# A change to a kernel

A Trainium2 kernel in raw Bass. Each change is traced through the code before it is run; then its result is given, and at the end why.

## The inputs

From the reference program:

~~~python
D_MODEL = 1024
BATCH = 1
SEQ = 1024
DEPTH = 1
CHUNK = 64
Q_BLOCK = 128
HEAD_DIM = 64
N_HEADS_FOX = 8
N_HEADS_DSA = 8
IDX_HEADS = 8
IDX_DIM = 64
TOPK_MAX = 256
ROPE_THETA = 10000.0
N_GROUPS = 4
EXPERTS_PER_GROUP = 8
N_EXPERTS = N_GROUPS * EXPERTS_PER_GROUP
TOP_K_INNER = 2
D_EXPERT = 512
EPS = 1e-6
W_FOX = N_HEADS_FOX * HEAD_DIM
W_DSA = N_HEADS_DSA * HEAD_DIM
IN_SPLITS = (W_FOX, W_FOX, W_FOX, N_HEADS_FOX,
             W_DSA, HEAD_DIM, HEAD_DIM,
             IDX_HEADS * IDX_DIM, IDX_DIM, IDX_HEADS,
             D_MODEL, D_MODEL)
IN_COLS = 3 * W_FOX + N_HEADS_FOX + W_DSA + 2 * HEAD_DIM + IDX_HEADS * IDX_DIM + IDX_DIM + IDX_HEADS + 2 * D_MODEL
POOL_WINDOWS = (2, 4, 8, 16)
POOL_GROUPS = len(POOL_WINDOWS)
POOL_WIDTH = D_MODEL // 2
POOL_GROUP_DIM = POOL_WIDTH // POOL_GROUPS
RNN_WIDTH = D_MODEL
RNN_HEADS = 16
RNN_HEAD_DIM = RNN_WIDTH // RNN_HEADS
RNN_CONV = 4
LRU_C = 8.0
D_FF = 3 * D_MODEL
FFN_CONV = 3
PLE_DIM = 256
N_BRANCH = 2
def setup_inputs(seed=0):
    out = dict(first_inputs(seed))
    for name, value in second_inputs(seed + 1).items():
        if name != "x":
            out[name + "_2"] = value
    return out
def setup_inputs(seed=0):
    import zlib
    import numpy as np
    out = dict(_drawn_inputs(seed))
    spreads = {}
    factors = {'norm1_g': 4.293,
     'b_gate': 8.0,
     'qn_fox': 8.0,
     'kn_fox': 8.0,
     'qn_dsa': 8.0,
     'kn_dsa': 8.0,
     'router_b_grp': 33.189,
     'router_b_exp': 30.842,
     'b_rg_gates_2': 21.748,
     'ffn_conv_b_2': 5.176,
     'g_ple_gate_2': 8.0,
     'g_ple_post_2': 3.818,
     'norm2_g': 3.838,
     'g_mix_pre_2': 2.877,
     'g_mix_post_2': 3.319,
     'pool_scale_2': 3.786,
     'g_ffn_post_2': 3.512}
    for name, (base, spread) in spreads.items():
        noise = np.random.default_rng([zlib.crc32(name.encode()), seed]).standard_normal(out[name].shape)
        drawn = base * np.exp(spread * noise) if base else spread * noise
        out[name] = __import__('jax').numpy.asarray(drawn.astype(out[name].dtype))
    for name, factor in factors.items():
        out[name] = (out[name] * factor).astype(out[name].dtype)
    return out
~~~

## The kernel

This version passes the check below. Parts that the changes do not touch are left out, as marked.

~~~python
from contextlib import ExitStack
import numpy as np
import concourse.bass as bass
from concourse import mybir
F32 = mybir.dt.float32
F32R = mybir.dt.float32r
BF16 = mybir.dt.bfloat16
I32 = mybir.dt.int32
ACT = mybir.ActivationFunctionType
ALU = mybir.AluOpType
AX = mybir.AxisListType
ds = bass.ds
P = 128
D = 1024
T = 1024
KD = D // P
NB = T // P
HALF = 512
# ... lines 19 to 21 left out
EPS = 1e-6
SCALE = HD ** -0.5
NEG = -1e30
N_GRP, N_EXP, PER_GRP = 4, 32, 8
FE = 512
# ... lines 27 to 29 left out
SLOTS = (2 * T + N_EXP * (P - 1)) // P
FAR = 3e38
ROUND = 1.5 * 2.0 ** 23
# ... lines 33 to 74 left out
N0 = {}
_at = 0
for _name, _n in ITEMS:
    N0[_name] = _at
# ... lines 79 to 83 left out
def program(nc, A, out):
    alloc = nc.alloc_sbuf_tensor_at
    sems, suffix = {}, ""
    def S(name):
        if name not in sems:
            sems[name] = nc.alloc_semaphore(name=name + suffix)
        return sems[name]
# ... lines 91 to 100 left out
    o_bh, o_bl, o_c = o_b, o_b + 32768, o_b + 65536
    o_t = place(16384)
# ... lines 103 to 105 left out
    Ah = alloc("Ah", [P, KD, T], F32R, offset=o_ah)
    Al = alloc("Al", [P, KD, T], F32R, offset=o_al)
    Bh = alloc("Bh", [P, KD, T], F32R, offset=o_bh)
    Bl = alloc("Bl", [P, KD, T], F32R, offset=o_bl)
    C = alloc("C", [P, KD, T], F32, offset=o_c)
    TT = alloc("TT", [P, 4, T], F32, offset=o_t)
    def small(name, shape, dt=F32):
        n = int(np.prod(shape[1:])) * (2 if dt == BF16 else 4)
        return alloc(name, shape, dt, offset=place((n + 31) // 32 * 32))
    ident = small("ident", [P, P])
    identb = small("identb", [P, P], BF16)
    causb = small("causb", [P, P], BF16)
    meanD = small("meanD", [P, P])
# ... lines 119 to 122 left out
    MOD = small("MOD", [P, 48])
    cact = small("cact", [P, 2, 8])
    gm = small("gm", [P, 2, 8])
    fb = small("fb", [P, NH])
    eps = small("eps", [P, 1])
# ... lines 128 to 152 left out
    FZ = alloc("FZ", [P, 6, NB, NH], F32, offset=o_b + 16384)
# ... lines 154 to 156 left out
    IK = alloc("IK", [P, T], F32, offset=o_b + 24576)
    nFb = [alloc(f"nFb{h}", [P, T], F32, offset=o_ah + 4096 * h) for h in range(4)]
    Pb = [alloc(f"Pb{i}", [P, T], F32, offset=(o_ah + 16384 if i < 2 else o_al - 8192) + 4096 * i) for i in range(6)]
# ... lines 160 to 169 stand in the diff
    rT = R("rT", [P, NB, N_EXP], 2560)
    rO1 = R("rO1", [P, NB, N_EXP], 3584)
# ... lines 172 to 192 stand in the diff
    IDC = small("IDC", [P, 1], I32)
    sp8 = small("sp8", [P, 3, KD])
    pfix = small("pfix", [P, 4, 16])
    IDD = small("IDD", [P, 1], I32)
    IW = small("IW", [P, NB, 8])
    assert at <= 229344, at
    PIECES, UPS = 12, 8
# ... lines 200 to 202 left out
    Xs = alloc("Xs", [P, D], F32, offset=o_t)
# ... lines 204 to 225 left out
    acc = [nc.alloc_psum_tensor(f"acc{i}", [P, T], F32) for i in range(2)]
    XX = nc.alloc_psum_tensor("XX", [P, T], F32)
    X = [XX[:, i * HALF:(i + 1) * HALF] for i in range(2)]
    Y = nc.alloc_psum_tensor("Y", [P, T], F32)
    dram = lambda name, shape, dt=F32: nc.dram_tensor(name, shape, dt).ap()
    x0T = dram("x0T", [D, T])
    gates1 = dram("gates1", [2 * D, T])
# ... lines 233 to 239 stand in the diff
    x3T = dram("x3T", [D, T])
    x4T = dram("x4T", [D, T])
    tiles = lambda t: t.rearrange("(m p) n -> p m n", p=P)
    w_land = [S("w_land0"), S("w_land1")]
    w_lo, w_used = S("w_lo"), S("w_used")
    acc_free = [S("acc_free0"), S("acc_free1")]
# ... lines 246 to 249 left out
    WOUT = A["w_out"][0].rearrange("(k p) n -> p k n", p=P)
# ... lines 251 to 266 left out
    block = stage.enter_context(nc.Block())
    chains = {}
    def chain(e, name):
        if name not in chains:
            chains[name] = Chain(e, S(f"{name}_step"))
        chains[name].e = e
        return chains[name]
    taken = [0, 0]
    def take(r):
        taken[r] += 1
        return taken[r] - 1 or None
    def product_run(pe, n0, n, ih, il, k=KD, k0=0):
        with pe.Fori(0, n // 2) as i:
            for r in range(2):
                product(pe, n0 + 2 * i + r, r, ih, il, k, k0, free=i + taken[r])
        taken[0] += n // 2
        taken[1] += n // 2
    def load(sp, n, r, src, k=KD, m=P, first=False, part=0):
        if not first:
            sp.wait_ge(w_lo, n - 1)
        sp.dma_start(wraw[:, r, 0:k, part:part + m], src).then_inc(w_land[r], 16)
    def load_run(sp, n0, n, src_of, k=KD):
        with sp.Fori(0, n // 2) as i:
            for r in range(2):
                load(sp, n0 + 2 * i + r, r, src_of(2 * i + r), k)
    def split(pool, n, r, land, k=KD, m=P, first=False):
        ch = chain(pool, "pool")
# ... lines 294 to 301 left out
        ch = chain(pool, "pool")
# ... lines 303 to 307 left out
    def product(pe, n, r, ih, il, k=KD, k0=0, m=P, free=None, ready=None, after=None, ahead=None):
# ... lines 309 to 311 left out
        for j in range(k):
# ... lines 313 to 316 left out
            for h in range(2):
                o = acc[r][0:m, h * HALF:(h + 1) * HALF]
                cols = slice(h * HALF, (h + 1) * HALF)
# ... lines 320 to 342 left out
        ch = chain(pool, "pool")
# ... lines 344 to 351 left out
        ch(pool.affine_select(out=causb[:], in_=causb[:], compare_op=ALU.is_ge, fill=NEG, base=0,
                              pattern=[[-1, P]], channel_multiplier=1))
        ch(pool.affine_select(out=strict[:], in_=strict[:], compare_op=ALU.is_gt, fill=0.0, base=0,
                              pattern=[[1, P]], channel_multiplier=-1))
# ... lines 356 to 397 left out
        ch = chain(act, "act")
# ... lines 399 to 408 left out
        ch = chain(dve, "dve")
# ... lines 410 to 423 left out
    LN_EXP = "natural_log_exp_and_others"
    def mean_square(tag, src, tmp, wait, summed=0, on_pe=False):
# ... lines 426 to 437 left out
        def _(pe):
            if not on_pe:
                pe.wait_ge(S(tag + "_sum"), KD)
            for m in range(KD if on_pe else 1):
                if on_pe:
                    pe.wait_ge(S(tag + "_sq"), m + 1)
                add_mean(pe, tmp[:, m % 2 if on_pe else 2, :], m == 0, m == KD - 1 or not on_pe,
                         tag + ("_sum" if on_pe else "_mean"))
# ... lines 446 to 462 left out
        ch = chain(act, "act")
        act.wait_ge(S(mean_done[0]), mean_done[1])
        ch(act.activation(r, Y[:], ACT.Ln, bias=eps[:]))
        ch(act.activation(r, r, ACT.Exp, scale=-0.5))
# ... lines 467 to 472 left out
    def split_rows(tag, m, act=None, dve=None, gain=None):
        if act is not None:
            act.activation(Ah[:, m, :], C[:, m, :], ACT.Copy, scale=gain(m)).then_inc(S(tag + "_hi"), 1)
        if dve is not None:
            dve.wait_ge(S(tag + "_hi"), m + 1)
            dve.scalar_tensor_tensor(Al[:, m, :], C[:, m, :], gain(m), Ah[:, m, :].bitcast(F32), ALU.mult, ALU.subtract)\
               .then_inc(S(tag + "_lo"), 1)
    def normed(tag, src, rstd, gain, shift, dh, dl, wait, keep=False):
# ... lines 481 to 516 left out
    def _(pe):
        for q in range(2):
            ada_columns(pe, TT[:, 2 + q, :], X[1][:, (1 - q) * 8:(1 - q) * 8 + 8], q + 1)
# ... lines 520 to 578 left out
    def _(pool):
        for n in range(Q0 + 12):
            split(pool, n, n % 2, landed[n], m=HD + 16 if n == 5 else P, first=n < 2)
# ... lines 582 to 652 left out
        ch = chain(act, "act")
# ... lines 654 to 776 left out
        ch = chain(dve, "dve")
# ... lines 778 to 799 left out
        z, e, l, t, fz, before = (FZ[:, k, :, :] for k in (0, 1, 2, 3, 4, 5))
# ... lines 801 to 979 left out
        ch = chain(dve, "dve")
# ... lines 981 to 1023 left out
    def _(act):
        ch = chain(act, "act")
        def exps(s):
            w = SCW[units[s // 2][2]]
            act.wait_ge(S("s_max"), s + 1)
            act.activation(Pb[s % 6][:, 0:w], Pb[s % 6][:, 0:w], ACT.Exp, bias=nmax(s), scale=-1.0,
                           accum_out=psum(s)).then_inc(S("exps"), 1)
        def turned(s):
            if s >= 4:
                act.wait_ge(S("pv"), s // 2 - 1)
            for i, (c, n) in enumerate(groups[s]):
                g = g0[s] + i
                act.wait_ge(S("p_turned"), g + 1)
                act.activation(PT[s % 4][:, c:c + n, :], X[g % 2][:, 0:n * P].rearrange("p (a b) -> p a b", b=P),
                               ACT.Copy).then_inc(S("pt_ready"), 1)
        def out_of_bank(u):
            kind, j, b = units[u]
            act.wait_ge(S("pv"), u + 1)
            cols = slice((b - 3) * P, (b + 1) * P)
            dst = OF if kind == "fox" else OD
            act.activation(dst[:, j, cols], Y[:, cols], ACT.Copy).then_inc(S("o_out"), 1)
# ... lines 1045 to 1057 left out
        for j in range(8):
            src = OF if j < 4 else OD
            act.activation(Ah[:, j, :], src[:, j % 4, :], ACT.Copy).then_inc(S("o_hi"), 1)
    @block.vector
    def _(dve):
        ch = chain(dve, "dve")
        for j in range(8):
            dve.wait_ge(S("o_hi"), 8 if j == 4 else j + 1)
            src = OF if j < 4 else OD
            ch(dve.tensor_tensor(Al[:, j, :], src[:, j % 4, :], Ah[:, j, :].bitcast(F32), ALU.subtract))
            dve.sem_inc(S("o_lo"), 1)
    @block.sync
    def _(sp):
# ... lines 1071 to 1074 left out
        def gate_pair(m, r):
            for g in range(2):
                sp.dma_start(TT[:, 2 * r + g, :], gates1[ds(m * P + g * D, P), :]).then_inc(S(f"gate_in{r}"), 16)
# ... lines 1078 to 1082 left out
        with sp.Fori(1, 4) as i:
            for r in range(2):
                weights(2 * i + r)
# ... lines 1086 to 1096 stand in the diff
            product(pe, N0["proj"] + r, r, Ah, Al, 4, 4 * r, free=take(r), ready=(S("o_lo"), 4 * r))
        with pe.Fori(0, 7) as m:
            for r in range(2):
# ... lines 1100 to 1108 stand in the diff
        with dve.Fori(0, 4) as i:
            ch.enter(i, 8)
            for r in range(2):
                m = 2 * i + r
                dve.wait_ge(S(f"gate_in{r}"), i * 32 + 32)
                for g in range(2):
                    dve.wait_ge(w_used, 2 * m + N0["proj"] + g + 1)
                    ch(dve.tensor_tensor(TT[:, 2 * r + g, :], TT[:, 2 * r + g, :], acc[g][:], ALU.mult))
                    dve.sem_inc(acc_free[g], 1)
                ch(dve.tensor_tensor(TT[:, 2 * r, :], TT[:, 2 * r, :], TT[:, 2 * r + 1, :], ALU.add))
                dve.sem_inc(S("merge_sum"), 1)
                dve.wait_ge(S("merge_hi"), m + 1)
# ... lines 1121 to 1126 stand in the diff
            ch(dve.scalar_tensor_tensor(C[:, m, :], acc[m % 2][:], MOD[:, 16 + m:17 + m], C[:, m, :],
# ... lines 1128 to 1133 stand in the diff
        with act.Fori(0, 4) as i:
            for r in range(2):
# ... lines 1136 to 1208 stand in the diff
            if b < NB:
                last = pe.matmul(o, strict[:], rOb[:, b, :], start=True, stop=(b == 0))
# ... lines 1211 to 1229 stand in the diff
        act.sem_inc(S("gap_exp"), 1)
# ... lines 1231 to 1241 stand in the diff
            ch(dve.tensor_reduce(largest, x, AX.X, ALU.max))
            ch(dve.tensor_tensor(onehot, x, along(largest, n), ALU.is_equal))
            ch(dve.tensor_tensor(onehot, onehot, every(rI[:, N_EXP - n:], n), ALU.mult))
            ch(dve.tensor_reduce(first, onehot, AX.X, ALU.max))
            ch(dve.tensor_tensor(onehot, every(rI[:, N_EXP - n:], n), along(first, n), ALU.is_equal))
        grp = rGg[:]
# ... lines 1248 to 1254 left out
        first_largest(rG[:], N_EXP, rO1[:], gap)
        ch(dve.scalar_tensor_tensor(rG[:], rO1[:], 2 * NEG, rG[:], ALU.mult, ALU.add))
        first_largest(rG[:], N_EXP, rO2[:], top)
        ch(dve.tensor_tensor(gap, top, gap, ALU.subtract))
# ... lines 1259 to 1270 stand in the diff
        ch(dve.memset(taken_by, 0.0))
        for j in range(T // P):
# ... lines 1273 to 1311 stand in the diff
    @block.sync
    def _(sp):
        def expert(s):
            return sp.value_load(SLOTE[0:1, ds(s, 1)], min_val=0, max_val=N_EXP - 1)
        def up_piece(e, q):
            sp.dma_start(mraw[:, q, 0:FE], piece(EW1, e * UPS + q)).then_inc(S(f"m_land{q}"), 16)
            sp.dma_start(mraw[:, q, FE:], piece(EW3, e * UPS + q)).then_inc(S(f"m_land{q}"), 16)
        def down_piece(e, q):
            sp.dma_start(mraw[:, q, :], piece(EW2, e * 4 + q - UPS)).then_inc(S(f"m_land{q}"), 16)
# ... lines 1321 to 1333 stand in the diff
                sp.wait_ge(S("up_lo"), s * UPS + q + 1)
                up_piece(e, q)
        def down_of(s):
            e = expert(s)
            for q in range(UPS, PIECES):
                sp.wait_ge(S("down_lo"), s * 4 + (q - UPS + 1))
# ... lines 1340 to 1345 left out
        down_of(end)
        sp.wait_ge(S("up_lo"), end * UPS + UPS)
# ... lines 1348 to 1354 stand in the diff
                .then_inc(S("xs_in"), 16)
        pool.wait_ge(S("h2_st"), 16 * NB)
# ... lines 1357 to 1365 left out
        def next_rows(s):
            pool.wait_ge(S("x_turned"), s + 2)
            pool.wait_ge(S("slot_rows"), s + 3)
            pool.sem_inc(S("gathers"), 1)
            gather()
        pool.wait_ge(S("slot_rows"), 1)
        gather()
# ... lines 1373 to 1378 stand in the diff
            next_rows(s)
            scatter(s - 1)
# ... lines 1381 to 1383 left out
    def _(pe):
# ... lines 1385 to 1390 left out
        def up(s):
            pe.wait_ge(S("x_lo"), s * 2 + 2)
            for k in range(UPS):
                pe.wait_ge(S("up_lo"), s * UPS + k + 1)
                for h in range(2):
                    o, cols = acc[0][:, h * FE:(h + 1) * FE], slice(h * FE, (h + 1) * FE)
# ... lines 1397 to 1405 left out
        def down(s):
            pe.wait_ge(S("h_lo"), s + 1)
            pe.wait_ge(S("y_out"), s + 1)
            for j in range(4):
                q = UPS + j
                pe.wait_ge(S("down_lo"), s * 4 + j + 5)
                for h in range(2):
                    o, cols = acc[1][:, h * HALF:(h + 1) * HALF], slice(h * HALF, (h + 1) * HALF)
# ... lines 1414 to 1431 left out
    def _(act):
# ... lines 1433 to 1440 left out
        def high_up(s, q, first=False):
# ... lines 1442 to 1444 left out
            act.activation(mhi[:, q, :], mraw[:, q, :], ACT.Copy).then_inc(S("up_hi"), 1)
        def high_down(s, j):
            act.wait_ge(S(f"m_land{UPS + j}"), s * 16 + 16)
            act.wait_ge(S("down_used"), s * 4 + j + 1)
            act.activation(mhi[:, UPS + j, :], mraw[:, UPS + j, :], ACT.Copy).then_inc(S("down_hi"), 1)
        def result(s):
            act.wait_ge(S("down_used"), s * 4 + 8)
            act.wait_ge(S("ys_free"), s + 1)
            act.activation(YO[:], acc[1][:], ACT.Copy).then_inc(S("y_out"), 1)
        def slot(s, first=False, last=False):
# ... lines 1455 to 1457 left out
            act.wait_ge(S("up_used"), s * UPS + UPS)
# ... lines 1459 to 1465 left out
            act.activation(HTh[:], Y[:, 0:HALF].rearrange("p (m n) -> p m n", m=4), ACT.Copy).then_inc(S("h_hi"), 1)
# ... lines 1467 to 1470 left out
        slot(0, first=True)
        with act.Fori(1, end) as s:
            slot(s)
        slot(end, last=True)
# ... lines 1475 to 1478 left out
    def _(dve):
# ... lines 1480 to 1484 left out
        def low_up(s, q):
            dve.wait_ge(S("up_hi"), s * UPS + q + 1)
            dve.tensor_tensor(mlo[:, q, :], mraw[:, q, :], mhi[:, q, :].bitcast(F32), ALU.subtract)\
               .then_inc(S("up_lo"), 1)
        def low_down(s, j):
            q = UPS + j
            dve.wait_ge(S("down_hi"), s * 4 + j + 1)
            dve.tensor_tensor(mlo[:, q, :], mraw[:, q, :], mhi[:, q, :].bitcast(F32), ALU.subtract)\
               .then_inc(S("down_lo"), 1)
        def place(s):
# ... lines 1495 to 1501 stand in the diff
        for q in range(UPS):
            low_up(0, q)
        def slot(s, first=False, last=False):
# ... lines 1505 to 1510 left out
            if not last:
                dve.wait_ge(S("xs_in"), s * 16 + 32)
                dve.tensor_copy(IDC[:], IDX[:, ds(s + 2, 1)]).then_inc(S("slot_rows"), 1)
# ... lines 1514 to 1518 left out
            dve.tensor_tensor(HTl[:], Y[:, 0:HALF].rearrange("p (m n) -> p m n", m=4), HTh[:].bitcast(F32),
                              ALU.subtract).then_inc(S("h_lo"), 1)
        end = last_slot(dve)
        slot(0, first=True)
        with dve.Fori(1, end) as s:
            slot(s)
        slot(end, last=True)
        place(end)
    def sum_rows(dve, b):
        ch = chain(dve, "dve")
# ... lines 1529 to 1534 left out
    def _(sp):
        sp.wait_ge(S("experts_done"), 1)
        for b in range(NB):
            sp.dma_start(G12[:, :, b, :], ys[2 * b * P:2 * (b + 1) * P, :].rearrange("(p k) n -> p k n", k=2))\
              .then_inc(S(f"y_in{b}"), 16)
    @block.vector
    def _(dve):
        for b in range(3):
            sum_rows(dve, b)
    stage.close()
    lasting = [n for n in sems if n.startswith(("w_", "acc_free", "y_in")) or n in ("x1T_in", "y_sum", "act_step", "dve_step", "pool_step")]
# ... lines 1546 to 1549 left out
    block = stage.enter_context(nc.Block())
# ... lines 1551 to 1581 left out
        ch = chain(pool, "pool")
# ... lines 1583 to 1614 left out
        ch = chain(act, "act")
# ... lines 1616 to 1630 left out
        ch = chain(dve, "dve")
# ... lines 1632 to 1678 left out
        ch = chain(act, "act")
# ... lines 1680 to 1712 left out
            act.sem_inc(S("mult"), 1)
# ... lines 1714 to 1732 left out
        ch = chain(dve, "dve")
# ... lines 1734 to 1864 left out
    def _(pool):
        ch = chain(pool, "pool")
        with pool.Fori(0, 8) as i:
            ch.enter(i, 2)
            for r in range(2):
                split(pool, N0["mix"] + 2 * i + r, r, i * 16 + landed[N0["mix"] + r], (4, 8)[r])
            ch.leave(8)
        split_run(pool, N0["wo"], 8)
# ... lines 1873 to 1887 left out
        ch = chain(dve, "dve")
# ... lines 1889 to 1901 left out
                dve.sem_inc(S("merged"), 1)
            ch.leave(4)
    @block.scalar
    def _(act):
        ch = chain(act, "act")
        with act.Fori(0, 4) as i:
            for r in range(2):
                m = 2 * i + r
                act.wait_ge(S("merge_sum"), m + 1)
                act.activation(row(Ah, m), TT[:, 2 * r, :], ACT.Copy).then_inc(S("merge_hi"), 1)
# ... lines 1912 to 1919 left out
    def finish(tag, gain, residual_in, stored, result, next_weights, split_as=None, split_gain=None):
# ... lines 1921 to 1932 left out
        def _(sp):
            next_weights(sp)
            for m in range(KD):
                sp.wait_ge(S(tag + "_added"), m + 1)
                sp.dma_start(result[m * P:(m + 1) * P, :], C[:, m, :]).then_inc(S(stored), 16)
# ... lines 1938 to 1944 left out
    def _(act):
        for m in range(KD):
            act.wait_ge(S("n4_added"), m + 1)
            split_rows("n5", m, act=act, gain=gain5)
            if m >= 2:
                act.wait_ge(S("n5_sum"), m - 1)
            act.activation(TT[:, m % 2, :], C[:, m, :], ACT.Square).then_inc(S("n5_sq"), 1)
        root(act, "n5", R5, ("n5_sum", KD))
    @block.tensor
    def _(pe):
        def after(j):
            pe.wait_ge(S("n5_sq"), j + 1)
            add_mean(pe, TT[:, j % 2, :], j == 0, j == KD - 1, "n5_sum")
        product(pe, N0["ffn0"], 0, Ah, Al, free=take(0), ready=(S("n5_lo"), 0), after=after)
# ... lines 1959 to 1962 left out
        def _(sp):
            with sp.Fori(0 if c else 1, 8) as j:
                for r in range(2):
                    load(sp, n0 + 2 * j + r, r, WUP[:, :, ds(j * P + (c * D + r * D_FF), P)])
            load_run(sp, n0 + 16, 8, lambda m: WDN[:, c * KD:(c + 1) * KD, ds(m * P, P)])
        @block.gpsimd
        def _(pool):
            split_run(pool, n0, 24)
# ... lines 1971 to 2052 left out
    def _(sp):
        sp.wait_ge(w_used, N0["ffn2"] + 24)
        sp.dma_start(RG[:], tiles(x3T)).then_inc(S("x3T_in"), 16)
        sp.dma_start(PR[:], A["p_2"][0, 0].rearrange("(b p) n -> p b n", p=P)).then_inc(S("p_in"), 16)
# ... lines 2057 to 2061 left out
    def _(pe):
        pe.wait_ge(S("p_in"), 16)
        for k in range(2):
            pe.wait_ge(acc_free[k], take(k))
            for b in range(NB):
                last = pe.transpose(acc[k][:, b * P:(b + 1) * P], PR[:, b, k * P:(k + 1) * P], ident[:])
            last.then_inc(S("p_turned"), 1)
    mean_square("n7", C, TT, lambda act, m: act.wait_ge(S("n6_added"), m + 1), on_pe=True)
    @block.scalar
    def _(act):
        for k in range(2):
            act.wait_ge(S("p_turned"), k + 1)
            act.activation(pTh[:, k, :], acc[k][:], ACT.Copy).then_inc(S("p_hi"), 1)
    @block.vector
    def _(dve):
        ch = chain(dve, "dve")
        for k in range(2):
            dve.wait_ge(S("p_hi"), k + 1)
            ch(dve.tensor_tensor(pTl[:, k, :], acc[k][:], pTh[:, k, :].bitcast(F32), ALU.subtract))
            dve.sem_inc(acc_free[k], 1)
            dve.sem_inc(S("p_lo"), 1)
# ... lines 2083 to 2085 left out
    def _(sp):
        load_run(sp, N0["plep"] + 2, 6, lambda m: WPP[:, :, ds(m * P + 2 * P, P)], k=2)
        load_run(sp, N0["pleg"], 8, lambda m: WPG[:, :, ds(m * P, P)])
        sp.wait_ge(S("n6_added"), KD)
        sp.wait_ge(S("x4T_st"), 16 * KD)
        sp.dma_start(RG[:], tiles(x4T)).then_inc(S("x4T_in"), 16)
    @block.gpsimd
    def _(pool):
        split_run(pool, N0["plep"], 8, k=2)
        split_run(pool, N0["pleg"], 8)
    @block.tensor
    def _(pe):
        pe.wait_ge(S("p_lo"), 2)
        product_run(pe, N0["plep"], 8, pTh, pTl, 2)
# ... lines 2100 to 2103 left out
        ch = chain(act, "act")
# ... lines 2105 to 2108 left out
    def _(pe):
        pe.wait_ge(S("n7_lo"), KD)
        product_run(pe, N0["pleg"], 8, Ah, Al)
# ... lines 2112 to 2126 left out
        ch = chain(dve, "dve")
# ... lines 2128 to 2136 left out
    def _(pe):
        pe.wait_ge(S("result"), 1)
        for b in range(NB):
            pe.wait_ge(acc_free[b % 2], take(b % 2))
            for m in range(KD):
                last = pe.transpose(acc[b % 2][:, m * P:(m + 1) * P], C[:, m, b * P:(b + 1) * P], ident[:])
            last.then_inc(S("out_turned"), 1)
    @block.sync
    def _(sp):
        for b in range(NB):
            sp.wait_ge(S("out_row"), b + 1)
            sp.dma_start(out[0, b * P:(b + 1) * P, :], AF[:, b, :]).then_inc(S("out_st"), 16)
        sp.wait_ge(S("out_st"), 16 * NB)
# ... lines 2150 to 2181 left out
~~~

## The check

Each version is built for the chip and then run in the instruction-level simulator with its race detector on. The run must end, and the outputs must be finite and agree with the reference within bounds. A version can fail by a data race, a semaphore race, a deadlock, NaN or inf, wrong values, a read of memory that it has not written, or a refusal by the build. The simulator fills memory that was never written with NaN and refuses most reads of bytes that still belong to an earlier tile.

## Change 1, to the kernel above

~~~diff
--- before.py
+++ after.py
@@ -160,10 +160,13 @@
     PT = [alloc(f"PT{i}", [P, NB, P], F32, offset=(o_ah + 24576 if i < 2 else o_b + 81920) + 4096 * i) for i in range(4)]
     OF = alloc("OF", [P, 4, T], F32, offset=o_al + 16384)
     OD = alloc("OD", [P, 4, T], F32, offset=o_b)
-    rw = alloc("rw", [P, KD, 36], F32, offset=o_bh)
-    rwh = alloc("rwh", [P, KD, 36], F32R, offset=o_bh + 1152)
-    rwl = alloc("rwl", [P, KD, 36], F32R, offset=o_bh + 2304)
-    rbias = alloc("rbias", [P, 36], F32, offset=o_bh + 3456)
+    o_rw = o_t + 12288
+    rw = alloc("rw", [P, KD, 36], F32, offset=o_rw)
+    rwh = alloc("rwh", [P, KD, 36], F32R, offset=o_rw + 1152)
+    rwl = alloc("rwl", [P, KD, 36], F32R, offset=o_rw + 2304)
+    rbias = alloc("rbias", [P, 36], F32, offset=o_rw + 3456)
+    rbb = alloc("rbb", [P, 36], F32, offset=o_rw + 3616)
+    SHROW = alloc("SHROW", [P, D], F32, offset=o_bh)
     R = lambda name, shape, off, dt=F32: alloc(name, shape, dt, offset=o_bh + 4096 + off)
     rL = R("rL", [P, NB, 36], 0)
     rG = R("rG", [P, NB, N_EXP], 1536)
@@ -172,21 +175,23 @@
     rO2 = R("rO2", [P, NB, N_EXP], 4608)
     rOb = R("rOb", [P, NB, N_EXP], 5632, BF16)
     rK = R("rK", [P, NB, N_EXP], 6656)
-    rS = R("rS", [P, 12, NB], 7680)
+    rS = R("rS", [P, 16, NB], 7680)
     rI = R("rI", [P, N_EXP], 8192)
     rGg = R("rGg", [P, NB, N_GRP], 8448)
     rN = R("rN", [P, N_EXP], 8704)
     rNt = R("rNt", [P, 4, N_EXP], 9344)
     rSi = R("rSi", [P, SLOTS + 1], 9856)
     rTk = R("rTk", [P, 2, NB], 10048, I32)
-    rZ = R("rZ", [SLOTS + 1, P], 11808, I32)
-    rLi = R("rLi", [SLOTS + 1, P], 10784, I32)
-    rLf = R("rLf", [SLOTS + 1, P], 11296)
+    rIo = R("rIo", [P, P], 10784)
+    rNo = R("rNo", [P, P], 11296, I32)
+    rV = R("rV", [P, 2, NB], 11808)
+    PLACE = alloc("PLACE", [P, 2 * NB, P], F32, offset=o_bh + 20544)
+    ROWAT = alloc("ROWAT", [P, 2 * NB, SLOTS + 1], F32, offset=o_bh + 28736)
+    UPTO = alloc("UPTO", [P, SLOTS + 1, N_EXP], F32, offset=o_t + 4096)
     rLT = alloc("rLT", [N_GRP + N_EXP, T], F32, offset=o_bh + 16448)
     hrow = alloc("hrow", [P, NB, D], F32, offset=o_bl)
     SLOTE = small("SLOTE", [P, SLOTS + 1], I32)
     NSL = small("NSL", [P, 2], I32)
-    POS = small("POS", [P, 2, NB], I32)
     WTOK = small("WTOK", [P, 2, NB])
     IDX = small("IDX", [P, SLOTS + 1], I32)
     DST = small("DST", [P, SLOTS + 1], I32)
@@ -233,7 +238,6 @@
     nFd = dram("nFd", [NH, T])
     x1T = dram("x1T", [D, T])
     h2rows = dram("h2rows", [T, D])
-    slotlist = dram("slotlist", [(SLOTS + 1) * P, 1], I32)
     ys = dram("ys", [2 * T, D])
     x2T = dram("x2T", [D, T])
     gates2 = dram("gates2", [2 * D, T])
@@ -1086,11 +1090,44 @@
                 sp.wait_ge(S("merged"), 2 * i + r - 1)
                 gate_pair(2 * i + r, r)
         sp.dma_start(C[:], tiles(x0T)).then_inc(S("x0T_in"), 16)
-        load_run(sp, N0["wout"], 8, lambda m: WOUT[:, :, ds(m * P, P)])
+        def x1_out(m):
+            sp.wait_ge(S("x1_done"), m + 1)
+            if m:
+                sp.wait_ge(S("x1T_st"), 16 * m)
+            sp.dma_start(x1T[m * P:(m + 1) * P, :], C[:, m, :]).then_inc(S("x1T_st"), 16)
+        for m in range(KD):
+            load(sp, N0["wout"] + m, m % 2, WOUT[:, :, m * P:(m + 1) * P])
+            if m == 2:
+                sp.wait_ge(S("merged"), 8)
+                sp.dma_start(rw[:, :, 0:N_GRP], A["router_w_grp"][0].rearrange("(k p) n -> p k n", p=P)).then_inc(S("rt_in"), 16)
+                sp.dma_start(rw[:, :, N_GRP:], A["router_w_exp"][0].rearrange("(k p) n -> p k n", p=P)).then_inc(S("rt_in"), 16)
+                sp.dma_start(rbias[:, 0:N_GRP], A["router_b_grp"].broadcast_to([P, N_GRP])).then_inc(S("rt_in"), 16)
+                sp.dma_start(rbias[:, N_GRP:], A["router_b_exp"].broadcast_to([P, N_EXP])).then_inc(S("rt_in"), 16)
+            if m >= 3:
+                x1_out(m - 3)
+        for m in range(KD - 3, KD):
+            x1_out(m)
+            if m == KD - 2:
+                sp.wait_ge(w_used, N0["wout"] + 8)
+                sp.dma_start(rI[:], A["from_end"].broadcast_to([P, N_EXP])).then_inc(S("rt2_in"), 16)
+                sp.dma_start(rTk[:], A["result_row"]).then_inc(S("rt2_in"), 16)
+                sp.dma_start(rNo[:], A["no_row"].broadcast_to([P, P])).then_inc(S("rt2_in"), 16)
     @block.gpsimd
     def _(pool):
         split_run(pool, N0["proj"], 16, k=4)
         split_run(pool, N0["wout"], 8)
+    LOGITS = N_GRP + N_EXP
+    shift2 = lambda j: MOD[:, 24 + j:25 + j]
+    gain2 = lambda m: gm[:, 1, m:m + 1]
+    def route(pe, j):
+        pe.wait_ge(S("n2_lo"), j + 1)
+        for h in range(2):
+            o, cols = Y[0:LOGITS, h * HALF:(h + 1) * HALF], slice(h * HALF, (h + 1) * HALF)
+            pe.matmul(o, rwh[:, j, :], Ah[:, j, cols], start=(j == 0), stop=False)
+            pe.matmul(o, rwh[:, j, :], Al[:, j, cols], start=False, stop=False)
+            last = pe.matmul(o, rwl[:, j, :], Ah[:, j, cols], start=False, stop=(j == KD - 1))
+        if j == KD - 1:
+            last.then_inc(S("logits"), 1)
     @block.tensor
     def _(pe):
         for r in range(2):
@@ -1100,9 +1137,23 @@
                 product(pe, 2 * m + N0["proj"] + 2 + r, r, Ah, Al, 4, 4 * r, free=m + taken[r])
         taken[0] += 7
         taken[1] += 7
-        product(pe, N0["wout"], 0, Bh, Bl, free=take(0), ready=(S("merged"), 0))
-        product(pe, N0["wout"] + 1, 1, Bh, Bl, free=take(1))
-        product_run(pe, N0["wout"] + 2, 6, Bh, Bl)
+        for m in range(KD):
+            product(pe, N0["wout"] + m, m % 2, Bh, Bl, free=take(m % 2), ready=None if m else (S("merged"), 0))
+            if m == 1:
+                pe.wait_ge(S("rt_split"), 1)
+                for j in range(KD):
+                    last = pe.matmul(X[1][:, 0:LOGITS], shift2(j).broadcast_to([P, P]), rw[:, j, :],
+                                     start=(j == 0), stop=(j == KD - 1))
+                last.then_inc(S("shift_logits"), 1)
+            if m == 3:
+                pe.wait_ge(S("router_bias"), 1)
+                for j in range(KD):
+                    last = pe.matmul(XX[:, j * P:(j + 1) * P], shift2(j).broadcast_to([P, P]), ident[:],
+                                     start=True, stop=True)
+                last.then_inc(S("shift_row_ps"), 1)
+            if m:
+                route(pe, m - 1)
+        route(pe, KD - 1)
     @block.vector
     def _(dve):
         ch = chain(dve, "dve")
@@ -1121,6 +1172,14 @@
                 ch(dve.tensor_tensor(row(Bl, m), TT[:, 2 * r, :], row(Bh, m).bitcast(F32), ALU.subtract))
                 dve.sem_inc(S("merged"), 1)
             ch.leave(4)
+        def low_and_sum(m):
+            split_rows("n2", m, dve=dve, gain=gain2)
+            dve.wait_ge(S("n2_sq"), m + 1)
+            if m == 0:
+                ch(dve.tensor_copy(TT[:, 2, :], TT[:, 0, :]))
+            else:
+                ch(dve.tensor_tensor(TT[:, 2, :], TT[:, 2, :], TT[:, m % 2, :], ALU.add))
+            dve.sem_inc(S("n2_sum"), 1)
         dve.wait_ge(S("x0T_in"), 16)
         for m in range(KD):
             dve.wait_ge(w_used, N0["wout"] + m + 1)
@@ -1128,6 +1187,18 @@
                                         ALU.mult, ALU.add))
             dve.sem_inc(acc_free[m % 2], 1)
             dve.sem_inc(S("x1_done"), 1)
+            if m == 0:
+                dve.wait_ge(S("rt_in"), 16 * 4)
+                ch(dve.tensor_copy(rwh[:], rw[:]))
+                ch(dve.tensor_tensor(rwl[:], rw[:], rwh[:].bitcast(F32), ALU.subtract))
+                dve.sem_inc(S("rt_split"), 1)
+            if m == 2:
+                dve.wait_ge(S("shift_logits"), 1)
+                ch(dve.tensor_tensor(rbb[:], X[1][:, 0:LOGITS], rbias[:], ALU.add))
+                dve.sem_inc(S("router_bias"), 1)
+            if m:
+                low_and_sum(m - 1)
+        low_and_sum(KD - 1)
     @block.scalar
     def _(act):
         ch = chain(act, "act")
@@ -1136,73 +1207,62 @@
                 m = 2 * i + r
                 act.wait_ge(S("merge_sum"), m + 1)
                 act.activation(row(Bh, m), TT[:, 2 * r, :], ACT.Copy).then_inc(S("merge_hi"), 1)
+        def gained(m):
+            act.wait_ge(S("n2_lo"), m + 1)
+            act.wait_ge(S("x1T_st"), 16 * (m + 1))
+            act.activation(C[:, m, :], C[:, m, :], ACT.Copy, scale=gain2(m)).then_inc(S("n2_gained"), 1)
+        act.preload_act_table_set(LN_EXP)
+        for m in range(KD):
+            if m == KD - 1:
+                gained(m - 1)
+                act.wait_ge(S("shift_row_ps"), 1)
+                act.wait_ge(w_used, N0["wout"] + 8)
+                act.activation(SHROW[:], XX[:], ACT.Copy).then_inc(S("shift_row"), 1)
+            act.wait_ge(S("x1_done"), m + 1)
+            split_rows("n2", m, act=act, gain=gain2)
+            if m >= 2:
+                act.wait_ge(S("n2_sum"), m - 1)
+            act.activation(TT[:, m % 2, :], C[:, m, :], ACT.Square).then_inc(S("n2_sq"), 1)
+            if 0 < m < KD - 1:
+                gained(m - 1)
+        gained(KD - 1)
+    BY_POOL = 5
+    root2, root2_t = rS[:, 8, :], rS[:, 9, :]
     @block.sync
     def _(sp):
-        for m in range(KD):
-            sp.wait_ge(S("x1_done"), m + 1)
-            sp.dma_start(x1T[m * P:(m + 1) * P, :], C[:, m, :]).then_inc(S("x1T_st"), 16)
-        sp.wait_ge(w_used, N0["wout"] + 8)
-        sp.dma_start(rw[:, :, 0:N_GRP], A["router_w_grp"][0].rearrange("(k p) n -> p k n", p=P)).then_inc(S("rt_in"), 16)
-        sp.dma_start(rw[:, :, N_GRP:], A["router_w_exp"][0].rearrange("(k p) n -> p k n", p=P)).then_inc(S("rt_in"), 16)
-        sp.dma_start(rbias[:, 0:N_GRP], A["router_b_grp"].broadcast_to([P, N_GRP])).then_inc(S("rt_in"), 16)
-        sp.dma_start(rbias[:, N_GRP:], A["router_b_exp"].broadcast_to([P, N_EXP])).then_inc(S("rt_in"), 16)
-        sp.dma_start(rI[:], A["from_end"].broadcast_to([P, N_EXP])).then_inc(S("rt_in"), 16)
-        sp.dma_start(rTk[:], A["result_row"]).then_inc(S("rt_in"), 16)
-    def squares_after_merge(act, m):
-        if m == 0:
-            act.wait_ge(S("merged"), 8)
-        act.wait_ge(S("x1_done"), m + 1)
-    mean_square("n2", C, TT, squares_after_merge)
-    @block.vector
-    def _(dve):
-        ch = chain(dve, "dve")
-        dve.wait_ge(S("rt_in"), 16 * 6)
-        ch(dve.tensor_copy(rwh[:], rw[:]))
-        ch(dve.tensor_tensor(rwl[:], rw[:], rwh[:].bitcast(F32), ALU.subtract))
-        dve.sem_inc(S("rt_split"), 1)
-    normed("n2", C, TT[:, 2, :], lambda m: gm[:, 1, m:m + 1], lambda m: MOD[:, 24 + m:25 + m], Ah, Al,
-           lambda dve: dve.wait_ge(S("x1T_st"), 16 * KD), keep=True)
-    LOGITS = N_GRP + N_EXP
-    @block.sync
-    def _(sp):
-        sp.dma_start(rZ[:], A["no_row"].broadcast_to([SLOTS + 1, P])).then_inc(S("none_in"), 16)
-        sp.wait_ge(S("none_in"), 16)
-        sp.dma_start(slotlist.rearrange("(s p) a -> s (p a)", p=P), rZ[:]).then_inc(S("none_st"), 16)
         for b in range(NB):
-            sp.wait_ge(S("h2_row"), b + 1)
+            if b < BY_POOL:
+                sp.wait_ge(S("h2_row"), b + 1)
+            else:
+                sp.wait_ge(S("h2_late_row"), b - BY_POOL + 1)
             sp.dma_start(h2rows[b * P:(b + 1) * P, :], hrow[:, b, :]).then_inc(S("h2_st"), 16)
-        sp.wait_ge(S("scattered"), 16 * 2 * NB)
-        sp.dma_start(rLi[:], slotlist.rearrange("(s p) a -> s (p a)", p=P)).then_inc(S("list_in"), 16)
     @block.gpsimd
     def _(pool):
-        pool.wait_ge(S("none_st"), 16)
-        pool.wait_ge(S("rt_in"), 16 * 6)
-        pool.wait_ge(S("routed"), 2)
-        for k in range(2):
-            for b in range(NB):
-                pool.indirect_dma_start(slotlist, bass.IndirectOffsetOnAxis(ap=POS[:, k, b:b + 1], axis=0),
-                                        rTk[:, k, b:b + 1], None).then_inc(S("scattered"), 16)
+        ch = chain(pool, "pool")
+        for b in range(BY_POOL):
+            pool.wait_ge(S("h2_scaled"), b + 1)
+            ch(pool.tensor_tensor(hrow[:, b, :], hrow[:, b, :], SHROW[:], ALU.add))
+            pool.sem_inc(S("h2_row"), 1)
     @block.tensor
     def _(pe):
-        pe.wait_ge(S("rt_split"), 1)
-        for j in range(KD):
-            pe.wait_ge(S("n2_lo"), j + 1)
-            for h in range(2):
-                o, cols = Y[0:LOGITS, h * HALF:(h + 1) * HALF], slice(h * HALF, (h + 1) * HALF)
-                pe.matmul(o, rwh[:, j, :], Ah[:, j, cols], start=(j == 0), stop=False)
-                pe.matmul(o, rwh[:, j, :], Al[:, j, cols], start=False, stop=False)
-                last = pe.matmul(o, rwl[:, j, :], Ah[:, j, cols], start=False, stop=(j == KD - 1))
-        last.then_inc(S("logits"), 1)
+        def turn_block(b):
+            pe.wait_ge(acc_free[b % 2], take(b % 2))
+            for m in range(KD):
+                last = pe.transpose(acc[b % 2][:, m * P:(m + 1) * P], C[:, m, b * P:(b + 1) * P], ident[:])
+            last.then_inc(S("h2_turned"), 1)
+        pe.wait_ge(S("shift_row"), 1)
+        pe.wait_ge(S("n2_sum"), KD)
+        for b in range(NB):
+            last = pe.matmul(X[1][:, b:b + 1], TT[:, 2, b * P:(b + 1) * P], meanD[:, 0:1], start=True, stop=True)
+        last.then_inc(S("n2_mean"), 1)
         pe.wait_ge(S("logits"), 2)
         for b in range(NB):
             last = pe.transpose(X[0][:, b * LOGITS:(b + 1) * LOGITS], rLT[:, b * P:(b + 1) * P],
                                 ident[0:LOGITS, 0:LOGITS])
         last.then_inc(S("logits"), 1)
-        for b in range(NB):
-            pe.wait_ge(acc_free[b % 2], take(b % 2))
-            for m in range(KD):
-                last = pe.transpose(acc[b % 2][:, m * P:(m + 1) * P], C[:, m, b * P:(b + 1) * P], ident[:])
-            last.then_inc(S("h2_turned"), 1)
+        pe.wait_ge(S("n2_gained"), KD)
+        for b in range(NB - 1):
+            turn_block(b)
         pe.wait_ge(S("chosen"), 1)
         for b in range(NB + 1):
             o = Y[:, HALF + b * N_EXP:HALF + (b + 1) * N_EXP]
@@ -1211,19 +1271,27 @@
             for c in range(b):
                 last = pe.matmul(o, onesb[:], rOb[:, c, :], start=(b == NB and c == 0), stop=(c == b - 1))
         last.then_inc(S("routed"), 1)
-        pe.wait_ge(S("routed"), 4)
-        pe.transpose(X[0][:, 0:SLOTS + 1], rLf[:], ident[0:SLOTS + 1, 0:SLOTS + 1]).then_inc(S("routed"), 1)
+        turn_block(NB - 1)
+        pe.wait_ge(S("routed"), 2)
+        for c in range(2 * NB):
+            last = pe.matmul(X[0][:, 0:SLOTS + 1], PLACE[:, c, :], ROWAT[:, c, :], start=(c == 0), stop=(c == 2 * NB - 1))
+        last.then_inc(S("routed"), 1)
     @block.scalar
     def _(act):
         ch = chain(act, "act")
         act.wait_ge(S("logits"), 1)
         ch(act.activation(rLT[:], Y[0:LOGITS, :], ACT.Copy))
         act.sem_inc(S("logits"), 1)
-        for b in range(NB):
+        act.wait_ge(S("n2_mean"), 1)
+        ch(act.activation(root2, X[1][:, 0:NB], ACT.Ln, bias=eps[:]))
+        ch(act.activation(root2, root2, ACT.Exp, scale=-0.5))
+        act.sem_inc(S("n2_root"), 1)
+        act.wait_ge(S("n2_root"), 2)
+        for b in range(BY_POOL):
             act.wait_ge(S("h2_turned"), b + 1)
-            ch(act.activation(hrow[:, b, :], acc[b % 2][:], ACT.Copy))
+            ch(act.activation(hrow[:, b, :], acc[b % 2][:], ACT.Copy, scale=root2[:, b:b + 1]))
             act.sem_inc(acc_free[b % 2], 1)
-            act.sem_inc(S("h2_row"), 1)
+            act.sem_inc(S("h2_scaled"), 1)
         act.wait_ge(S("gaps"), 1)
         ch(act.activation(rGg[:], rGg[:], ACT.Exp))
         ch(act.activation(rS[:, 3, :], rS[:, 2, :], ACT.Exp))
@@ -1231,11 +1299,27 @@
     @block.vector
     def _(dve):
         ch = chain(dve, "dve")
+        dve.wait_ge(S("rt2_in"), 16 * 3)
+        ch(dve.tensor_copy(rIo[:], rNo[:]))
+        ch(dve.tensor_scalar(rIo[:], rIo[:], float(2 * T), None, ALU.subtract))
+        ch(dve.tensor_copy(rV[:], rTk[:]))
+        ch(dve.tensor_scalar(rV[:], rV[:], 1.0, None, ALU.add))
+        dve.wait_ge(S("n2_root"), 1)
+        ch(dve.scalar_tensor_tensor(root2_t, root2, -0.5, root2, ALU.mult, ALU.mult))
+        ch(dve.scalar_tensor_tensor(root2_t, X[1][:, 0:NB], EPS, root2_t, ALU.add, ALU.mult))
+        ch(dve.scalar_tensor_tensor(root2, root2_t, 1.5, root2, ALU.add, ALU.mult))
+        dve.sem_inc(S("n2_root"), 1)
+        def late_row(b):
+            dve.wait_ge(S("h2_turned"), b + 1)
+            ch(dve.scalar_tensor_tensor(hrow[:, b, :], acc[b % 2][:], root2[:, b:b + 1], SHROW[:], ALU.mult, ALU.add))
+            dve.sem_inc(acc_free[b % 2], 1)
+            dve.sem_inc(S("h2_late_row"), 1)
         dve.wait_ge(S("logits"), 3)
         along = lambda t, n: t.unsqueeze(2).broadcast_to([P, NB, n])
         every = lambda t, n: t.unsqueeze(1).broadcast_to([P, NB, n])
-        ch(dve.tensor_tensor(rL[:], X[0][:, 0:NB * LOGITS].rearrange("p (b n) -> p b n", b=NB), every(rbias[:], LOGITS),
-                             ALU.add))
+        ch(dve.tensor_tensor(rL[:], X[0][:, 0:NB * LOGITS].rearrange("p (b n) -> p b n", b=NB), along(root2, LOGITS),
+                             ALU.mult))
+        ch(dve.tensor_tensor(rL[:], rL[:], every(rbb[:], LOGITS), ALU.add))
         g, e = rL[:, :, 0:N_GRP], rL[:, :, N_GRP:]
         top, first, gap, p2, norm, gw = (rS[:, k, :] for k in range(6))
         def first_largest(x, n, onehot, largest):
@@ -1259,12 +1343,8 @@
         dve.sem_inc(S("gaps"), 1)
         ch(dve.tensor_tensor(rOb[:], rO1[:], rO2[:], ALU.add))
         dve.sem_inc(S("chosen"), 1)
-        dve.wait_ge(S("gap_exp"), 1)
-        ch(dve.tensor_reduce(gw, grp, AX.X, ALU.add))
-        ch(dve.tensor_scalar(norm, p2, 1.0, None, ALU.add))
-        ch(dve.tensor_tensor(norm, norm, gw, ALU.mult))
-        ch(dve.reciprocal(WTOK[:, 0, :], norm))
-        ch(dve.tensor_tensor(WTOK[:, 1, :], WTOK[:, 0, :], p2, ALU.mult))
+        ch(dve.memset(Xs[:], 0.0))
+        late_row(BY_POOL)
         dve.wait_ge(S("routed"), 1)
         number, taken_by, after, before = (rNt[:, k, :] for k in range(4))
         ch(dve.tensor_copy(number, Y[:, HALF + NB * N_EXP:HALF + (NB + 1) * N_EXP]))
@@ -1273,39 +1353,57 @@
             ch(dve.scalar_tensor_tensor(taken_by, number, float(j * P), taken_by, ALU.is_gt, ALU.add))
         ch(dve.tensor_tensor_scan(after, taken_by, taken_by, 0.0, ALU.add, ALU.bypass))
         ch(dve.tensor_tensor(before, after, taken_by, ALU.subtract))
+        ch(dve.tensor_scalar(before, before, float(P), None, ALU.mult))
+        ch(dve.tensor_tensor(rK[:], Y[:, HALF:HALF + NB * N_EXP].rearrange("p (b n) -> p b n", b=NB),
+                             every(before, N_EXP), ALU.add))
+        pos, slot = rS[:, 10:12, :], rS[:, 12:14, :]
+        for k, o in enumerate((rO1, rO2)):
+            ch(dve.tensor_tensor(rT[:], o[:], rK[:], ALU.mult))
+            ch(dve.tensor_reduce(pos[:, k, :], rT[:], AX.X, ALU.add))
+        ch(dve.tensor_scalar(slot, pos, 1.0 / P, 0.5 - 0.25 / P, ALU.mult, ALU.subtract))
+        ch(dve.tensor_scalar(slot, slot, ROUND, None, ALU.add))
+        ch(dve.tensor_scalar(slot, slot, ROUND, None, ALU.subtract))
+        ch(dve.scalar_tensor_tensor(pos, slot, -float(P), pos, ALU.mult, ALU.add))
+        spread = lambda t, n: t.rearrange("p k b -> p (k b)").unsqueeze(2).broadcast_to([P, 2 * NB, n])
+        count_up = lambda n: rIo[:, 0:n].unsqueeze(1).broadcast_to([P, 2 * NB, n])
+        ch(dve.tensor_tensor(ROWAT[:], count_up(SLOTS + 1), spread(slot, SLOTS + 1), ALU.is_equal))
+        ch(dve.tensor_tensor(ROWAT[:], ROWAT[:], spread(rV[:], SLOTS + 1), ALU.mult))
+        ch(dve.tensor_tensor(PLACE[:], count_up(P), spread(pos, P), ALU.is_equal))
+        dve.sem_inc(S("routed"), 1)
+        for b in range(BY_POOL + 1, NB):
+            late_row(b)
+        dve.wait_ge(S("routed"), 3)
+        listed = X[0][:, 0:SLOTS + 1]
+        ch(dve.tensor_scalar(rSi[:], listed, 0.0, 4.0 * T, ALU.is_equal, ALU.mult))
+        ch(dve.scalar_tensor_tensor(rSi[:], listed, -1.0, rSi[:], ALU.add, ALU.add))
+        ch(dve.tensor_copy(DST[:], rSi[:]))
+        ch(dve.tensor_scalar(rSi[:], rSi[:], 0.5, -0.25, ALU.mult, ALU.add))
+        ch(dve.tensor_scalar(rSi[:], rSi[:], ROUND, None, ALU.add))
+        ch(dve.tensor_scalar(rSi[:], rSi[:], ROUND, None, ALU.subtract))
+        ch(dve.tensor_copy(IDX[:], rSi[:]))
+        ch(dve.tensor_copy(IDC[:], IDX[:, 0:1]))
+        dve.sem_inc(S("slot_rows"), 1)
         ch(dve.tensor_copy(NSL[:, 0:1], after[:, N_EXP - 1:N_EXP]))
         ch(dve.tensor_scalar(rS[:, 6, 0:1], after[:, N_EXP - 1:N_EXP], -1.0, None, ALU.add))
         ch(dve.tensor_copy(NSL[:, 1:2], rS[:, 6, 0:1]))
-        ch(dve.tensor_scalar(before, before, float(P), None, ALU.mult))
-        ch(dve.tensor_tensor(rK[:], Y[:, HALF:HALF + NB * N_EXP].rearrange("p (b n) -> p b n", b=NB),
-                             every(before, N_EXP), ALU.add))
-        for k, o in enumerate((rO1, rO2)):
-            ch(dve.tensor_tensor(rT[:], o[:], rK[:], ALU.mult))
-            ch(dve.tensor_reduce(top, rT[:], AX.X, ALU.add))
-            ch(dve.tensor_copy(POS[:, k, :], top))
-        dve.sem_inc(S("routed"), 1)
-        for s in range(SLOTS + 1):
-            ch(dve.tensor_scalar(number, after, float(s), None, ALU.is_le, ALU.add, accum_out=rSi[:, s:s + 1]))
+        ch(dve.tensor_tensor(UPTO[:], rIo[:, 0:SLOTS + 1].unsqueeze(2).broadcast_to([P, SLOTS + 1, N_EXP]),
+                             after.unsqueeze(1).broadcast_to([P, SLOTS + 1, N_EXP]), ALU.is_ge))
+        ch(dve.tensor_reduce(rSi[:], UPTO[:], AX.X, ALU.add))
         ch(dve.tensor_scalar(rSi[:], rSi[:], float(N_EXP - 1), None, ALU.min))
         ch(dve.tensor_copy(SLOTE[:], rSi[:]))
         dve.sem_inc(S("routed"), 1)
-        dve.wait_ge(S("list_in"), 16)
-        ch(dve.tensor_copy(rLf[:], rLi[:]))
-        dve.sem_inc(S("routed"), 1)
-        dve.wait_ge(S("routed"), 5)
-        ch(dve.tensor_copy(DST[:], X[0][:, 0:SLOTS + 1]))
-        ch(dve.tensor_scalar(rSi[:], X[0][:, 0:SLOTS + 1], 0.5, -0.25, ALU.mult, ALU.add))
-        ch(dve.tensor_scalar(rSi[:], rSi[:], ROUND, None, ALU.add))
-        ch(dve.tensor_scalar(rSi[:], rSi[:], ROUND, None, ALU.subtract))
-        ch(dve.tensor_copy(IDX[:], rSi[:]))
-        ch(dve.memset(Xs[:], 0.0))
-        dve.sem_inc(S("routed"), 1)
+        dve.wait_ge(S("gap_exp"), 1)
+        ch(dve.tensor_reduce(gw, grp, AX.X, ALU.add))
+        ch(dve.tensor_scalar(norm, p2, 1.0, None, ALU.add))
+        ch(dve.tensor_tensor(norm, norm, gw, ALU.mult))
+        ch(dve.reciprocal(WTOK[:, 0, :], norm))
+        ch(dve.tensor_tensor(WTOK[:, 1, :], WTOK[:, 0, :], p2, ALU.mult))
     EW1 = A["exp_w1"].rearrange("l e (k p) n -> (l e k) p n", p=P)
     EW3 = A["exp_w3"].rearrange("l e (k p) n -> (l e k) p n", p=P)
     EW2 = A["exp_w2"].rearrange("l e (k p) n -> (l e k) p n", p=P)
     piece = lambda t, i: t[ds(i, 1)].rearrange("a p n -> p (a n)")
     def slot_count(e):
-        e.wait_ge(S("routed"), 3)
+        e.wait_ge(S("routed"), 4)
         return e.value_load(NSL[0:1, 0:1], min_val=2 * T // P, max_val=SLOTS)
     def last_slot(e):
         return e.value_load(NSL[0:1, 1:2], min_val=2 * T // P - 1, max_val=SLOTS - 1)
@@ -1321,13 +1419,10 @@
         n = slot_count(sp)
         sp.wait_ge(S("h2_st"), 16 * NB)
         e = expert(0)
-        for q in range(5, UPS):
+        for q in range(UPS):
             up_piece(e, q)
         for q in range(UPS, PIECES):
             down_piece(e, q)
-        sp.wait_ge(S("routed"), 6)
-        for q in range(5):
-            up_piece(e, q)
         def up_after(s):
             e = expert(s + 1)
             for q in range(UPS):
@@ -1348,7 +1443,6 @@
         sp.dma_start(RG[:], tiles(x1T)).then_inc(S("x1T_in"), 16)
     @block.gpsimd
     def _(pool):
-        slot_count(pool)
         def gather():
             pool.indirect_dma_start(Xs[:], None, h2rows, bass.IndirectOffsetOnAxis(ap=IDC[:], axis=0),
                                     bounds_check=T - 1, oob_is_err=False)\
@@ -1373,6 +1467,7 @@
         pool.wait_ge(S("slot_rows"), 2)
         pool.wait_ge(S("x_turned"), 1)
         gather()
+        slot_count(pool)
         end = last_slot(pool)
         next_rows(0)
         with pool.Fori(1, end) as s:
@@ -1495,7 +1590,6 @@
             dve.wait_ge(S("ys_free"), s + 1)
             dve.tensor_copy(IDD[:], DST[:, ds(s, 1)]).then_inc(S("slot_dst"), 1)
         dve.sem_inc(S("down_lo"), 4)
-        dve.tensor_copy(IDC[:], IDX[:, 0:1]).then_inc(S("slot_rows"), 1)
         dve.wait_ge(S("xs_in"), 16)
         dve.tensor_copy(IDC[:], IDX[:, 1:2]).then_inc(S("slot_rows"), 1)
         rows_lo(0)
~~~

### Trace

1. Hunks in order.
- Allocations: `rw`, `rwh`, `rwl`, `rbias` move to `o_t + 12288`; `rbb`, `SHROW`, `rIo`, `rNo`, `rV`, `PLACE`, `ROWAT` and `UPTO` are new; `rS` gets 16 rows; `POS` and `slotlist` go.
- SP: `load_run` of wout is unrolled, with router loads at m=2 and x1 stores three behind.
- PE: eight wout products interleaved with `route`, the shift logits and the shift row.
- DVE: `low_and_sum` and `router_bias`. ACT: `gained`, `SHROW`, squares.
- Norm: the mean goes into X[1], the root into `rS` rows 8 and 9. Rows 0-4 are finished by Pool, 5-7 by DVE.
- Routing: one-hot matmul replaces the scatter; `routed` counts to 4; `WTOK` moves behind the fourth increment.
- Experts: SP issues pieces 0 to 7 together and loses `wait_ge(S("routed"), 6)`; `slot_count(pool)` moves; the `IDC` copy moves.

2. Bytes. TT[:,3] is `o_t+12288..16384`. `rbb` ends at 3616+144=3760, inside 4096. The last gate use of TT[:,3] precedes `merged` 8, which SP awaits. `rS` ends at 7680+512=8192, where `rI` starts. `rIo` 10784..11296, `rNo` ..11808 and `rV` ..11872 are disjoint. `SLOTS+1` is 48. `PLACE` takes 8192 bytes, 20544..28736, then `ROWAT` 3072, to 31808. `PLACE` starts where `rLT` ends (16448+4096=20544). Closed.

3. Do the interleaved products deadlock? m=0: PE product, DVE writes C[:,0] and `x1_done` 1, then awaits `rt_in` 64. SP issues those after load wout+2, which needs only the split of wout+0. PE m=1 finishes its product, then awaits `rt_split`. DVE m=1 does `low_and_sum(0)`, giving `n2_lo` 1 for `route(0)`; ACT supplied `n2_hi` and `n2_sq`. m=3: `router_bias` comes from DVE m=2, which needed `shift_logits` and product 2. m=7: ACT runs `gained(6)`, which needs `n2_lo` 7 from DVE m=7; that needs product 7 and ACT's earlier `n2_hi` 7. Its store is `x1_out(6)`, issued after `x1_done` 7. No cycle.

4. Does `gained` overwrite C too early? It awaits `n2_lo` m+1 and `x1T_st` 16(m+1), so the low split and the store are done. ACT's own square read C earlier; this is write-after-read behind another activation, not a read of new data, and whether it needs a wait of its own is not settled here. The stores wait for one another, so each multiple of 16 names one store. No fault is found.

5. PSUM. Bias logits use X[1]; DVE reads them before `router_bias`, and only then does PE fill XX. ACT reads XX before `shift_row`; PE awaits that before the mean columns in X[1]. Logits turn into X[0], the other bank. `route` keeps its accumulation in Y while wout uses acc; no other `start` touches Y's banks. For the later counts in Y's second bank, ACT's read ended with `logits` 2. Clean.

6. Values. Row = root·(gain·x1)+shift, and logits = root·(w·gain·x1)+(w·shift+bias), which agree. The root step is r·(1.5−0.5(ms+eps)r²). Slot: pos 0 gives −0.498, rounding to 0; 127 gives 0.494, to 0; 128 gives 0.502, to 1. An empty place gives 8192−1, and IDX 4095, beyond T−1. `rIo = rNo - 2T` must count 0..127; `no_row`'s contents are left out, so nothing is charged to it.

7. Rows and acc. Turns 0..6 need acc freed by ACT up to block 4. DVE frees block 5 before turn 7, and turn 7 precedes PE's wait for `routed` 2. DVE rows 6 and 7 see `h2_turned` 7 and 8. `routed` goes PE 1, DVE 2, PE 3, DVE 4, each behind the last. No hang and no ambiguous count.

8. Pool `tensor_tensor` on `hrow` and `SHROW` is SBUF only. `SHROW` and `hrow` are written after all wout products. `UPTO` covers `o_t+4096..10240`, TT[:,1] and half of TT[:,2]; the mean matmuls ended before `n2_root` 1. The expert buffers that may share those bytes are left out.

9. What did the removed `sp.wait_ge(S("routed"), 6)` protect? Formerly SP loaded pieces 5..11 after `routed` 3 and `h2_st`, but pieces 0..4 only after `routed` 6. Between those counts DVE still used `rSi`, `rLi` and `rLf` in the routing region at `o_bh+13952..15904`. A piece is 1024 F32, 4096 bytes, so five pieces are 20480. The routing tables other than `rLT` end at 4096+11808+512=16416, and `rLT` ends at 16448+4096=20544, just above 20480. The split at five fits `mraw` starting at `o_bh`, with pieces 8..11 landing on `hrow` at `o_bl`, which would need the `h2_st` wait. The `mraw` allocation is left out, so this is an inference from the removed guard.

10. What does DVE still read there after `routed` 4? The order is `ch(dve.tensor_copy(SLOTE[:], rSi[:]))`, `dve.sem_inc(S("routed"), 1)`, then `dve.wait_ge(S("gap_exp"), 1)`, `tensor_reduce(gw, grp, ...)`, `tensor_scalar(norm, p2, ...)`, the product, `reciprocal` and `WTOK[:, 1, :]`. `grp` is `rGg` at `o_bh+12544`; `p2`, `norm` and `gw` are rows of `rS` at `o_bh+11776..12288`. With that base they fall in piece 3 and piece 2.

11. Is anything ordering those reads against SP? SP awaits `routed` 4 in `slot_count`, then `h2_st` 128, then starts `for q in range(UPS)` at once. The last `h2_st` store follows `h2_late_row` 3, which DVE raised before `routed` 4. ACT's `gap_exp` orders ACT and DVE only. Later up pieces wait on `up_lo`, but the first set waits on nothing DVE does after the fourth increment. Formerly `WTOK` was finished before `routed` 2, so no such read remained. The DMA writes to pieces 2 and 3 and the DVE accesses to `rS` and `rGg` are unordered.

12. The earlier gather: `slot_rows` 1 follows the `Xs` memset and the `IDC` copy, and Pool's `h2_st` wait stays. `slot_rows` 2 follows `xs_in` 16. That holds.

13. Weighing: synchronization up to `routed` 4 is sound. The expected first failure is the race between first-slot weight loads and the late `WTOK` calculation, independent of timing if the inferred base is right. The left-out base and `no_row` are the uncertainties.

Verdict before the run: it fails with a data race (chance of passing: 27 in 100).

### Result

The version failed with a data race.

~~~text
RaceCondition: Single-core race (core 0)
WRITE(mraw_148) without proper synchronization with prior op READ(rS_123) which is Activation instruction #686, but this WRITE is only synchronized with Activation instructions through #684. The current op is SDMA packets on HWDGE queue of SP (qSPDynamicHW) engines 0,1,2,3,4,5,6,7,8,9,10,11,12,13,14,15 (#225 on engine 0).
Prior Instruction I-11168 : ACT Activation wait:S[act_step]>=262 out=[dt.float32@rS_123_set+24:[[128, 128], [1, 8]]] in=[dt.float32@rS_123_set+16:[[128, 128], [1, 8]], 0, 1, 0] func=ActivationFunctionType.Exp  update:S[act_step]++1
Current Instruction I-11399 :  SP DMACopy out=[dt.float32@mraw_148_set+2560:[[12288, 128], [1, 512]], R64[SP_bcreg0_lo:SP_bcreg0_hi]] in=[dt.float32@in_exp_w3_set:R[SP_tmp_11396][[512, 128], [1, 512]], R64[SP_bcreg0_lo:SP_bcreg0_hi]] queue=qSPDynamicHW mode=Copy oob_is_err=True cce_op=AluOpType.bypass single_packet=False ant_dge_precooked=True  update:S[m_land2]+=16
~~~

## Trying a fix

Steps 10 and 11 found it: `mraw_148` is the piece 2 load behind `m_land2`; `rS_123` is read by ACT's Exp #686, beyond the synchronized #684. `routed` 4 must follow `gap_exp` and the DVE reads for `WTOK`, so one moved increment covers both engines.

~~~diff
--- before.py
+++ after.py
@@ -1392,5 +1392,4 @@
         ch(dve.tensor_scalar(rSi[:], rSi[:], float(N_EXP - 1), None, ALU.min))
         ch(dve.tensor_copy(SLOTE[:], rSi[:]))
-        dve.sem_inc(S("routed"), 1)
         dve.wait_ge(S("gap_exp"), 1)
         ch(dve.tensor_reduce(gw, grp, AX.X, ALU.add))
@@ -1399,4 +1398,5 @@
         ch(dve.reciprocal(WTOK[:, 0, :], norm))
         ch(dve.tensor_tensor(WTOK[:, 1, :], WTOK[:, 0, :], p2, ALU.mult))
+        dve.sem_inc(S("routed"), 1)
     EW1 = A["exp_w1"].rearrange("l e (k p) n -> (l e k) p n", p=P)
     EW3 = A["exp_w3"].rearrange("l e (k p) n -> (l e k) p n", p=P)
~~~

SP reaches its first loads only after DVE has awaited `gap_exp` and finished with `rGg` and `rS`, so the ACT and DVE accesses both come first. `routed` still counts to 4. ACT reaches `gap_exp` through turned blocks 0 to 4 and `gaps`, none of which needs `routed` 4, so no cycle arises. The remaining risk is a second fault in the left-out expert buffers or in the values of `no_row`. Chance of passing: 80 in 100.

The patched version passed the check.

The pass confirms that with `routed` 4 behind the `WTOK` work no reported race remains and the values hold; the patched version was not run on a chip. The patch cures the fault and keeps the one-hot routing. It gives up the overlap of the `WTOK` work with the first weight loads. The block could also stand before DVE's wait for `routed` 3, which likewise puts it ahead of `routed` 4.

## Why change 1 failed

SP must be ordered behind every access to bytes that its loads overwrite; the code and the race report give this rule. Before the change, DVE took `gap_exp` and finished `WTOK` ahead of its own `routed` increments. On a chip, weights could replace the gap before it is read, or the Exp result could land in the weights; how often was not measured.

The trace in hindsight. The verdict before the run was right. Steps 9 to 11 decided it. Step 11 charged "The DMA writes to pieces 2 and 3 and the DVE accesses"; the reported pair has the ACT Exp instead, with the same missing order behind it.

Step 6 is false in "An empty place gives 8192−1, and IDX 4095". 4.0·T is 4096, so DST is 4095, and 4095·0.5 − 0.25 rounds to IDX 2047, still above T−1 = 1023.

Step 9 inferred the `mraw` base from the removed guard; the message confirms that `mraw` overlaps `rS`. Step 6's doubt about `no_row` was not settled by the race, but the same conversion stands in the patched version, which passed.

To carry over. When small calculations are moved past the semaphore increment that another queue takes as leave to overwrite their buffers, list every engine's accesses to those bytes, including the producer behind a moved wait, and check that the overwriting queue is ordered behind each of them, by this increment or by another wait.
